# A change to a kernel

A Trainium2 kernel in Tile. Each change is traced through the code before it is run; then its result is given, and at the end why.

## The inputs

From the reference program:

~~~python
D_MODEL = 1024
BATCH = 1
SEQ = 256
DEPTH = 2
GRID_W = 64
CTX_LEN = 256
N_MIXERS = 3
N_LAYERS_A = (DEPTH + 2) // N_MIXERS
N_LAYERS_B = (DEPTH + 1) // N_MIXERS
N_LAYERS_C = DEPTH // N_MIXERS
N_MOD = 6
HEAD_DIM = 64
N_HEADS = D_MODEL // (2 * HEAD_DIM)
V_HEAD_DIM = 2 * HEAD_DIM
Q_BLOCK = 128
ROPE_THETA = 10000.0
D_FF = 4 * D_MODEL
HYENA_EMB_DIM = 33
HYENA_FILTER_ORDER = 64
HYENA_SHORT_WIDTH = 3
HYENA_DECAY_TARGET = 1e-2
HYENA_FAST_DECAY_PCT = 0.3
HYENA_SLOW_DECAY_PCT = 1.5
CONV_WIDTH = 31
NORM_EPS = 1e-6
LN_EPS = 1e-5
DEPTH_2 = 1
MIX = D_MODEL // 2
GM_CHUNK = 128
GM_GROUPS = 4
GM_GW = MIX // GM_GROUPS
CONV_WIDTH_2 = 4
LRU_BLOCKS = 8
LRU_BW = MIX // LRU_BLOCKS
LRU_C = 8.0
N_HEADS_2 = 8
HEAD_DIM_2 = MIX // N_HEADS_2
N_KV = 2
HPG = N_HEADS_2 // N_KV
CMP_LEN = 32
CMP_STRIDE = 16
SLC_LEN = 64
SLC_TOPN = 8
WIN = 512
NSA_Q = N_HEADS_2 * HEAD_DIM_2
NSA_KV = N_KV * HEAD_DIM_2
POOL_WINDOWS = (2, 4, 8, 16)
POOL_GROUPS = len(POOL_WINDOWS)
EPS = 1e-6
def setup_inputs(seed=0):
    out = dict(first_inputs(seed))
    for name, value in second_inputs(seed + 1).items():
        if name != "x":
            out[name + "_2"] = value
    return out
def setup_inputs(seed=0):
    import zlib
    import numpy as np
    out = dict(_drawn_inputs(seed))
    spreads = {}
    factors = {'hy_b_short': 2.827,
     'hy_b_out': 29.431,
     'gm_norm_g_2': 32.541,
     'gm_b_2': 27.744,
     'lru_ba_2': 64.0,
     'lru_bx_2': 51.35,
     'cmp_pe_2': 59.614,
     'pool_scale_2': 22.033,
     'router_b_group_2': 56.104,
     'router_b_expert_2': 42.949,
     'final_norm_g_2': 8.366,
     'attn_subln': 3.244,
     'hy_b_in': 4.776,
     'conv_b_2': 6.045,
     'lru_wa_2': 3.603,
     'norm2_g_2': 8.0}
    for name, (base, spread) in spreads.items():
        noise = np.random.default_rng([zlib.crc32(name.encode()), seed]).standard_normal(out[name].shape)
        drawn = base * np.exp(spread * noise) if base else spread * noise
        out[name] = jnp.asarray(drawn.astype(out[name].dtype))
    for name, factor in factors.items():
        out[name] = (out[name] * factor).astype(out[name].dtype)
    return out
~~~

## The kernel

This version passes the check below. Parts that the changes do not touch are left out, as marked.

~~~python
import math
from contextlib import ExitStack
import numpy as np
import concourse.bass as bass
import concourse.tile as tile
from concourse import mybir
from concourse._compat import with_exitstack
F32 = mybir.dt.float32
F32R = mybir.dt.float32r
BF16 = mybir.dt.bfloat16
I32 = mybir.dt.int32
AF = mybir.ActivationFunctionType
ALU = mybir.AluOpType
AX = mybir.AxisListType
PSUM = bass.MemoryType.PSUM
D = 1024
# ... lines 17 to 22 stand in the diff
    p = np.arange(128)
    t = np.arange(256)
    out = {}
    inv = (10000.0 ** (-np.arange(16, dtype=f64) / 16)).astype(np.float32).astype(f64)
# ... lines 27 to 33 left out
    th = 2 * np.pi / 512 * (k + 0.5)
    fwd = np.outer(t, th)
# ... lines 36 to 39 left out
    out["idft"] = np.concatenate([rows(c.T / 256), rows(s.T / 256)], 1)
# ... lines 41 to 50 left out
    out["cvalid"] = ok.any(1).astype(f64).reshape(2, 128).T
# ... lines 52 to 68 left out
    ww = (np.float32(2.0 * math.pi) * t.astype(np.float32) / np.float32(256)).astype(np.float32)
    f = np.linspace(1e-4, 15, 16, dtype=np.float32)
    fw = (f[:, None] * ww[None, :]).astype(np.float32).astype(f64)
# ... lines 72 to 79 left out
    cols, at = [], {}
    o = 0
    for name, v in out.items():
        v = np.ascontiguousarray(v, dtype=np.float32)
        at[name] = (o, v.shape[1])
        o += v.shape[1]
        cols.append(v)
    return np.ascontiguousarray(np.concatenate(cols, 1)), at
_CONST, _AT = _host_consts()
class Kernel:
    def __init__(self, ctx, tc, a, cst, out, dbg=None):
        self.tc, self.nc, self.a, self.cst, self.out = tc, tc.nc, a, cst, out
        self.dbg = dbg or {}
        P = lambda name, bufs, **kw: ctx.enter_context(tc.tile_pool(name=name, bufs=bufs, **kw))
        self.cp = P("cp", 1)
        self.sp = P("sp", 4)
        self.raw_st = ExitStack()
        self.rawp = self.raw_st.enter_context(self.pool("rawp", 3, side="right"))
        self.hip = P("hip", 5)
        self.lop = P("lop", 5)
        self.acc = P("acc", 2, space=PSUM)
        self.psp = P("psp", 4, space=PSUM)
# ... lines 102 to 107 stand in the diff
        return self.psp.tile([128, 512], F32, name="ps")
    def c_dram(self, name, p=128):
        o, n = _AT[name]
        return self.cst[0:p, o:o + n]
    def const(self, name, p=128, pool=None, eng=None):
        o, n = _AT[name]
        t = (pool or self.cp).tile([128, n], F32, name="c_" + name)
        (eng or self.nc.scalar).dma_start(t[0:p, :], self.cst[0:p, o:o + n])
# ... lines 116 to 123 stand in the diff
            v = v.rearrange("p (a b) -> p a b", a=src.shape[1])
        self.nc.sync.dma_start(v, src)
        return t
    def split(self, hi, lo, src, scale=None):
        nc = self.nc
        if scale is None:
            nc.scalar.activation(hi, src, AF.Copy)
            nc.vector.tensor_sub(lo, src, hi.bitcast(F32))
# ... lines 132 to 139 stand in the diff
        for h in range(2):
            hi = self.hip.tile([128, 1024], F32R, name="whi")
            lo = self.lop.tile([128, 1024], F32R, name="wlo")
            if by == "c":
                v = rv[:, :, h * (b // 2):(h + 1) * (b // 2)]
                n = a
            else:
                v = rv[:, h * (a // 2):(h + 1) * (a // 2), :]
                n = a // 2
            hv, lv = (t.rearrange("p (a b) -> p a b", a=n) for t in (hi, lo))
            self.split(hv, lv, v)
            out.append((hv, lv))
        return out
    def mm3(self, out, lh, ll, rh, rl, start, stop, **kw):
        m = self.nc.tensor.matmul
        m(out, lh, rh, start=start, stop=False, **kw)
        m(out, lh, rl, start=False, stop=False, **kw)
        m(out, ll, rh, start=False, stop=stop, **kw)
    def small(self, n, name, p=128):
        return self.sp.tile([128, n], F32, name=name)
    def rstd(self, ss, n, name, scale=1.0 / D, eps=1e-6):
        r = self.small(n, name + "_r")
        self.nc.gpsimd.tensor_scalar(r, ss, scale, eps, op0=ALU.mult, op1=ALU.add)
        q = self.small(n, name + "_q")
        self.nc.gpsimd.tensor_tensor(q, r, self.mhalf[:, 0:n], op=ALU.pow)
        return q
    def evac(self, out, src):
        self.nc.scalar.activation(out, src, AF.Copy)
# ... lines 168 to 172 left out
    def setup(self):
        nc, a = self.nc, self.a
        cp = self.cp
        r0 = cp.tile([128, 128], F32, name="r0")
        r1 = cp.tile([128, 128], F32, name="r1")
        r2 = cp.tile([128, 128], F32, name="r2")
        for r in (r0, r1, r2):
# ... lines 180 to 184 left out
        self.h = cp.tile([128, 2, D], F32, name="h")
# ... lines 186 to 191 left out
        ident = cp.tile([128, 128], F32, name="ident")
        nc.gpsimd.memset(ident, 1.0)
        nc.gpsimd.affine_select(ident, ident, pattern=[[1, 128]], base=0, channel_multiplier=-1,
                                compare_op=ALU.is_equal, fill=0.0)
        self.ident = ident
        self.ones = cp.tile([128, 128], F32, name="ones")
        nc.vector.memset(self.ones, 1.0)
        self.mhalf = cp.tile([128, 16], F32, name="mhalf")
        nc.vector.memset(self.mhalf, -0.5)
        self.r0, self.r1, self.r2 = r0, r1, r2
        th = cp.tile([16, 128], F32, name="cth")
        nc.scalar.activation(th, r0[0:16, :], AF.Tanh, scale=0.5)
        nc.vector.scalar_tensor_tensor(th, th, 1.0, r0[0:16, :], op0=ALU.add, op1=ALU.mult)
        nc.vector.tensor_scalar(r0[0:16, :], th, 0.5, None, op0=ALU.mult)
        self.k0 = cp.tile([128, 128], F32, name="k0")
        self.k1 = cp.tile([128, 128], F32, name="k1")
        self.k2 = cp.tile([128, 128], F32, name="k2")
        pt = self.ps()
        nc.tensor.transpose(pt[:, 0:128], r0, ident)
        nc.vector.tensor_copy(self.k0, pt[:, 0:128])
    def setup_late(self):
        nc, a = self.nc, self.a
        r1, r2 = self.r1, self.r2
        q = nc.gpsimd
        rw = lambda ap: ap.rearrange("(k p) -> k p", p=128)
        q.dma_start(r1[0:24, :], rw(a["hy_b_in"][0]))
        q.dma_start(r1[24:96, :], a["hy_w_short"][0].rearrange("w (k p) -> (w k) p", p=128))
        q.dma_start(r1[96:120, :], rw(a["hy_b_short"][0]))
        q.dma_start(r2[0:8, :], rw(a["norm1_g_2"][0]))
        q.dma_start(r2[8:24, :], a["conv_w_2"][0].rearrange("w (k p) -> (w k) p", p=128))
        q.dma_start(r2[24:28, :], rw(a["conv_b_2"][0]))
        q.dma_start(r2[28:32, :], rw(a["lru_ba_2"][0]))
# ... lines 224 to 229 stand in the diff
        for r, k in ((r1, self.k1), (r2, self.k2)):
            pt = self.ps()
            nc.tensor.transpose(pt[:, 0:128], r, self.ident)
            nc.vector.tensor_copy(k, pt[:, 0:128])
    def mod_first(self, pool):
        nc, a = self.nc, self.a
        w = a["w_mod"][0].rearrange("(k p) n -> p k n", p=128)
        ps = [self.ps() for _ in range(2)]
        am = [pool.tile([128, D], F32, name=f"am{i}") for i in range(2)]
        for kc in range(8):
            raw = self.raw(w[:, kc, 0:2048])
            for n in range(2):
                nc.tensor.matmul(ps[n][0:2, :], self.k0[:, kc:16:8], raw[:, n * 512:n * 512 + 512],
                                 start=(kc == 0), stop=(kc == 7))
            for i in range(2):
                sc = self.k0[:, 8 * i + kc:8 * i + kc + 1]
                if kc == 0:
                    nc.vector.tensor_scalar(am[i], raw[:, 1024:2048], sc, None, op0=ALU.mult)
                else:
                    nc.vector.scalar_tensor_tensor(am[i], raw[:, 1024:2048], sc, am[i], op0=ALU.mult, op1=ALU.add)
# ... lines 250 to 252 left out
        pt = self.ps()
# ... lines 254 to 257 left out
        for c in range(8):
            nc.tensor.transpose(pt[:, 2 * c:2 * c + 2], m[:, c * 128:c * 128 + 128], self.ident[0:2, 0:2])
        sh, G = [], []
        for i in range(2):
            s = self.cp.tile([128, 8], F32, name=f"sh0_{i}")
            g = self.cp.tile([128, 8], F32, name=f"g0_{i}")
# ... lines 264 to 266 left out
            sh.append(s)
            G.append(g)
        return sh, G
    def mod_gen(self, l, j, gain=None, gate=None):
        nc, a = self.nc, self.a
        acc = self.gp.tile([128, D], F32, name="macc")
        nc.gpsimd.memset(acc, 0.0)
        nc.sync.dma_start(acc[0:1, :], a["b_mod"][l:l + 1, j * D:j * D + D])
        w = a["w_mod"][l].rearrange("(k p) n -> p k n", p=128)
        if gate is not None:
            g = self.gp.tile([128, D], F32, name="gate")
            nc.sync.dma_start(g, self.bcast(l * D, gate, D))
        for k2 in range(4):
            raw = self.raw(w[:, 2 * k2:2 * k2 + 2, j * D:j * D + D])
            for i in range(2):
                k = 2 * k2 + i
                nc.vector.scalar_tensor_tensor(acc, raw[:, i * D:i * D + D], self.k0[:, k:k + 1], acc,
# ... lines 284 to 317 left out
    def side(self, gen):
# ... lines 319 to 330 left out
    def xhat(self, src, x, t):
        nc = self.nc
        ss = self.small(1, "ss")
        nc.scalar.activation(x[:, t], src[:, t], AF.Square, accum_out=ss)
        r = self.rstd(ss, 1, "rs")
        nc.vector.tensor_scalar(x[:, t], src[:, t], r, None, op0=ALU.mult)
# ... lines 337 to 339 left out
    def post(self, acc, t, gate):
# ... lines 341 to 344 left out
        ss = self.small(1, "ssp")
        nc.scalar.activation(junk, y, AF.Square, accum_out=ss)
# ... lines 347 to 349 left out
    def norm_u(self, src, t, G, sh, hi, lo, col=0):
        nc, tr = self.nc, self.tr
        junk = tr.tile([128, D], BF16, name="junk")
        ss = self.small(2, "ss")
# ... lines 354 to 360 left out
        nc.vector.tensor_scalar(dg, self.ident, r, None, op0=ALU.mult)
        cs = slice(col + t * 128, col + t * 128 + 128)
        for q in range(2):
            pt = self.ps()
            for i in range(4):
                kc = 4 * q + i
                nc.tensor.matmul(pt[:, i * 128:i * 128 + 128], src[:, t, kc * 128:kc * 128 + 128], dg, start=True, stop=True)
            for i in range(4):
                kc = 4 * q + i
# ... lines 370 to 383 left out
    def units(self, acc, us, first=False, last=False, tmajor=False):
        order = [(i, t) for t in range(2) for i in range(len(us))] if tmajor else \
            [(i, t) for i in range(len(us)) for t in range(2)]
        for i, t in order:
            hi, lo, wh, wl = us[i]
            ts = slice(t * 128, t * 128 + 128)
            for h in range(2):
                hs = slice(h * 512, h * 512 + 512)
# ... lines 392 to 396 left out
    def proj_t(self, ps, w, hi, lo, cols=slice(0, 256)):
# ... lines 398 to 422 left out
    def diff_attention(self, pool, uhi, ulo):
# ... lines 424 to 434 left out
        lp = pool.tile([128, 2, 64], F32, name="lp", bufs=1)
# ... lines 436 to 438 left out
        nc.vector.tensor_reduce(ls, lp, axis=AX.X, op=ALU.add)
# ... lines 440 to 453 left out
        def project(hp):
# ... lines 455 to 478 left out
            for h in range(2):
                for t in (2, 3, 0, 1):
                    ts = slice(t * 128, t * 128 + 128)
                    for kk in range(4):
                        kc = 4 * h + kk
# ... lines 484 to 489 left out
        def attend(hp, q, k, v, oT):
# ... lines 491 to 530 left out
            ss = self.small(4, "sso")
            on = pool.tile([128, 4, 128], F32, name="on", bufs=1)
# ... lines 533 to 569 left out
    def mlp(self, l, kfp=None):
# ... lines 571 to 573 left out
        with self.pool(f"mlp{l}", 2) as pool:
# ... lines 575 to 585 left out
            hT = {}
            def stage_in(j):
# ... lines 588 to 596 left out
                hi = pool.tile([128, 2, 256], F32R, name="hhi", bufs=3)
                lo = pool.tile([128, 2, 256], F32R, name="hlo", bufs=3)
# ... lines 599 to 618 left out
    def filters(self, pool, kf):
        nc, a, tc = self.nc, self.a, self.tc
        k2 = self.k2
# ... lines 622 to 626 left out
        wo = self.rawp.tile([128, 2048], F32, name="raw")
# ... lines 628 to 654 left out
        draw = self.rawp.tile([128, 2048], F32, name="raw")
# ... lines 656 to 658 left out
        for half in range(2):
# ... lines 660 to 676 left out
            for i, op in ((0, ALU.add), (1, ALU.subtract)):
                x = pool.tile([128, 2, 512], F32, name="fsum")
                nc.vector.tensor_tensor(x, hf, hb, op=op)
                hi = pool.tile([128, 2, 512], F32R, name="fhi")
                lo = pool.tile([128, 2, 512], F32R, name="flo")
# ... lines 682 to 692 left out
    def hyena(self, kf):
# ... lines 694 to 697 left out
        with ExitStack() as st:
# ... lines 699 to 710 left out
            def table(name):
                thi = dp.tile([128, 2, 2, 256], F32R, name=name + "hi")
                tlo = dp.tile([128, 2, 2, 256], F32R, name=name + "lo")
# ... lines 714 to 729 left out
            def vx(half):
                for c2 in range(2):
                    cc = half * 4 + c2 * 2
                    zs = {}
                    for part in (1, 2):
                        ww = self.weight(w[:, :, part * D + cc * 128:part * D + cc * 128 + 256], "c")
# ... lines 736 to 749 left out
            def x0s(c2):
                ww = self.weight(w[:, :, c2 * 256:c2 * 256 + 256], "c")
# ... lines 752 to 755 left out
            def dft(half):
                thi, tlo = tabs["dft"]
                yh, yl = [], []
                cs = slice(half * 512, half * 512 + 512)
                for i in range(2):
                    yh.append(dp.tile([128, 2, 512], F32R, name=f"yh{i}"))
                    yl.append(dp.tile([128, 2, 512], F32R, name=f"yl{i}"))
# ... lines 763 to 778 left out
            def idft(half, y):
                thi, tlo = tabs["idft"]
                yh, yl = y
                res = []
                for c2 in range(2):
# ... lines 784 to 795 left out
                    hi = zp.tile([128, 2, 256], F32R, name="gyh")
                    lo = zp.tile([128, 2, 256], F32R, name="gyl")
                    self.split(hi.rearrange("p a b -> p (a b)"), lo.rearrange("p a b -> p (a b)"), s)
                    res.append((cc, (hi, lo)))
# ... lines 800 to 830 left out
    def hybrid(self):
        nc, a = self.nc, self.a
        k2 = self.k2
# ... lines 834 to 836 left out
        with ExitStack() as st:
            pool = st.enter_context(self.pool("hb"))
            wp = st.enter_context(self.pool("hbw", 2))
# ... lines 840 to 842 left out
            ys = {}
            for b in range(4):
                ys[b] = (pool.tile([128, 4, 256], F32R, name=f"ybh{b}"), pool.tile([128, 4, 256], F32R, name=f"ybl{b}"))
            for t in range(2):
# ... lines 847 to 883 stand in the diff
                    nc.scalar.activation(th, ps, AF.Tanh, scale=0.5)
                    if dp % 2 == 0:
                        wbr = self.weight(wb[b][:, :, dp * 256:dp * 256 + 512], "c")
                    pb = self.ps()
                    yh, yl = ys[b]
# ... lines 889 to 895 left out
                    if n == 0:
                        nc.vector.scalar_tensor_tensor(mg[:, dp], th, 1.0, pb, op0=ALU.add, op1=ALU.mult)
                    else:
                        nc.vector.scalar_tensor_tensor(th, th, 1.0, pb, op0=ALU.add, op1=ALU.mult)
                        nc.vector.tensor_add(mg[:, dp], mg[:, dp], th)
                    if n == 3:
                        mh = ep.tile([128, 2, 256], F32R, name=f"mhi{dp}")
                        ml = ep.tile([128, 2, 256], F32R, name=f"mlo{dp}")
                        self.split(mh.rearrange("p a b -> p (a b)"), ml.rearrange("p a b -> p (a b)"), mg[:, dp], scale=0.5)
# ... lines 905 to 912 left out
            for b in range(4):
                self.dump(f"y{b}h", ys[b][0])
                self.dump(f"y{b}l", ys[b][1])
            for t in range(2):
# ... lines 917 to 923 stand in the diff
        ww = self.weight(w[:, :, col:col + 256], "c")
        ps = self.ps()
        for i in range(2):
            self.proj_t(ps[:, i * 256:i * 256 + 256], ww[i], uhi, ulo)
            self.tick()
        return ps
    def gelu2(self, out, ps, wp):
        nc = self.nc
        s = wp.tile([128, 512], F32, name="g0")
        nc.scalar.activation(s, ps, AF.Square)
# ... lines 934 to 936 left out
        nc.vector.scalar_tensor_tensor(out, s, 1.0, ps, op0=ALU.add, op1=ALU.mult)
    def flat_split(self, y, sl, src, scale=None):
        hi, lo = (t[:, sl, :].rearrange("p a b -> p (a b)") for t in y)
        self.split(hi, lo, src, scale)
    def nsa_in(self, pool):
# ... lines 942 to 944 left out
        ps = [self.ps() for _ in range(2)]
        for k4 in range(2):
            raw = self.raw(w[:, 4 * k4:4 * k4 + 4, 2048:2560])
            for h in range(2):
                whi = self.hip.tile([128, 1024], F32R, name="whi")
                wlo = self.lop.tile([128, 1024], F32R, name="wlo")
                for k in range(2):
                    ks = slice(k * 512, k * 512 + 512)
                    rs = slice(h * 1024 + k * 512, h * 1024 + k * 512 + 512)
                    self.split(whi[:, ks].rearrange("p (c g d) -> p g c d", c=4, g=2),
                               wlo[:, ks].rearrange("p (c g d) -> p g c d", c=4, g=2),
                               raw[:, rs].rearrange("p (g c d) -> p g c d", c=4, g=2))
                for c in range(4):
                    dst = ps[c // 2][:, (c % 2) * 256:(c % 2) * 256 + 256]
                    for k in range(2):
                        lh, ll = (x[:, k * 512 + c * 128:k * 512 + c * 128 + 128] for x in (whi, wlo))
                        kc = 4 * k4 + 2 * h + k
                        self.mm3(dst, lh, ll, uhi[:, kc, :], ulo[:, kc, :], start=(kc == 0 and c % 2 == 0),
                                 stop=(kc == 7), skip_group_check=True)
# ... lines 964 to 966 left out
        for i in range(3):
            t = pool.tile([128, 2, 256], F32, name=f"kv{i}")
            ps = self.hproj(2560 + 256 * i)
            self.evac(t.rearrange("p a b -> p (a b)"), ps)
            kv.append(t)
        return qT, kv
    def nsa(self, pool, wp, y, qT, kv):
        nc, a = self.nc, self.a
        w, uhi, ulo = self.hb
        ident = self.ident
# ... lines 977 to 979 left out
        src = a["cmp_pe_2"][0].rearrange("c l d -> (c l) d")
# ... lines 981 to 991 left out
        pt = self.ps()
# ... lines 993 to 997 left out
        for c in range(2):
            w1 = self.rawp.tile([128, 2048], F32, name="raw")
# ... lines 1000 to 1002 left out
            src = kv[0][:, c, :].rearrange("p (n l) -> p n l", l=16)
# ... lines 1004 to 1021 left out
        hs, xs = hid[:, :, 0:15], x[:, :, 0:15]
        nc.scalar.activation(hs, hv, AF.Square)
        nc.vector.tensor_scalar(hs, hs, 0.044715, 1.0, op0=ALU.mult, op1=ALU.add)
        nc.vector.tensor_mul(hs, hs, hv)
        nc.scalar.activation(hs, hs, AF.Tanh, scale=GELU_C)
        nc.vector.scalar_tensor_tensor(hs, hs, 1.0, hv, op0=ALU.add, op1=ALU.mult)
        nc.vector.tensor_scalar(xs, hs, 0.5, None, op0=ALU.mult)
# ... lines 1029 to 1139 left out
        def values(c, g, eT):
# ... lines 1141 to 1148 left out
            hs = slice((j % 2) * 64, (j % 2) * 64 + 64)
# ... lines 1150 to 1175 left out
    def lru(self, pool, wp, y):
        nc, a = self.nc, self.a
        k2 = self.k2
# ... lines 1179 to 1198 left out
        for nm in ("lru_wa_2", "lru_wx_2"):
            t = pool.tile([128, 4, 128], F32, name="bd" + nm[4:6])
            nc.gpsimd.memset(t, 0.0)
            src = a[nm][0].rearrange("(c b) i j -> b i c j", b=2)
# ... lines 1203 to 1209 left out
                wt = pool.tile([128, 2, 256], F32, name="lw")
# ... lines 1211 to 1264 left out
    def gmlp(self, pool, wp, y):
# ... lines 1266 to 1275 left out
        for i in range(2):
            ww = self.weight(w[:, :, 512 + i * 256:768 + i * 256], "k")
            for h in range(2):
                for t in range(2):
                    for kk in range(4):
                        kc = 4 * h + kk
# ... lines 1282 to 1288 left out
        def rest():
            ss = self.small(2, "vss")
# ... lines 1291 to 1294 left out
            pt = self.psp.tile([128, 4, 128], F32, name="ps")
# ... lines 1296 to 1304 left out
            for c2 in range(2):
# ... lines 1306 to 1314 left out
                nc.vector.tensor_add(mx.rearrange("p (g t s) -> p g t s", g=2, t=2), pt.rearrange("p (g t s) -> p g t s", g=2, t=2),
                                     gb[:, 2 * c2:2 * c2 + 2, None, :].to_broadcast([128, 2, 2, 128]))
# ... lines 1317 to 1319 left out
        gen = self.side(rest())
        for c2 in range(2):
# ... lines 1322 to 1324 left out
            ug.append(g)
        return gen
    def pool_mixer(self, pool, wp, y):
        nc, a = self.nc, self.a
        k2 = self.k2
# ... lines 1330 to 1333 left out
        xs = []
        def rest():
            for g in range(4):
                x = xs[g]
                cur = x
                for k in range(g + 1):
                    d = 1 << k
                    nxt = wp.tile([128, Z + 256], F32, name="pls", bufs=3)
                    nc.vector.tensor_add(nxt[:, d:], cur[:, d:], cur[:, 0:Z + 256 - d])
                    if k < g:
                        nc.vector.memset(nxt[:, 0:d], 0.0)
                    cur = nxt
                pl = wp.tile([128, 256], F32, name="plp")
                nc.vector.tensor_mul(pl, cur[:, Z:], icnt[:, g * 256:g * 256 + 256])
                nc.vector.tensor_sub(pl, pl, x[:, Z:])
                yield
                pt = self.ps()
                nc.tensor.matmul(pt[:, 0:256], pw[:, g, :], pl, start=True, stop=True)
                self.split(y[0][:, g, :], y[1][:, g, :], pt[:, 0:256], scale=k2[:, 40 + g:41 + g])
                yield
        for c2 in range(2):
            ps = self.hproj(3352 + c2 * 256)
            for i in range(2):
                x = pool.tile([128, Z + 256], F32, name=f"plx{2 * c2 + i}")
                nc.gpsimd.memset(x[:, 0:Z], 0.0)
# ... lines 1359 to 1369 stand in the diff
        tlo = pool.tile([128, 2, D], F32R, name="tlo")
        tri = self.const("tri_lt", pool=pool)
        iota = self.const("iota", pool=pool)
        fold = self.const("fold", pool=pool)
        first = self.const("first", pool=pool)
        ident = self.ident
        sel = pool.tile([128, 2, 16], F32, name="sel")
        comb = pool.tile([128, 2, 16], F32, name="comb")
        slot = pool.tile([128, 2, 16], F32, name="slot")
# ... lines 1379 to 1412 stand in the diff
            def top(src, nm):
                m, o, q = T("m" + nm), T("o" + nm, 4), T("q" + nm)
                V.tensor_reduce(m, src, axis=AX.X, op=ALU.max)
                V.tensor_tensor(o, src, b4(m), op=ALU.is_equal)
                V.tensor_mul(o, o, fb)
                V.tensor_reduce(q, o, axis=AX.X, op=ALU.max)
                V.tensor_tensor(o, o, b4(q), op=ALU.is_equal)
                return m, o
            gm, go = top(gl, "g")
            ge, gw = T("ge", 4), T("gw")
            V.tensor_sub(ge, gl, b4(gm))
            nc.scalar.activation(ge, ge, AF.Exp)
            V.tensor_reduce(gw, ge, axis=AX.X, op=ALU.add)
            V.reciprocal(gw, gw)
            ig, tm = T("ig", 4), T("tm", 4, 4)
            V.tensor_mul(tm, el.rearrange("p t (g e) -> p t e g", g=4), go[:, :, None, :].to_broadcast([128, 2, 4, 4]))
            V.tensor_reduce(ig, tm, axis=AX.X, op=ALU.add)
            m1, o1 = top(ig, "1")
            i2 = T("i2", 4)
            V.scalar_tensor_tensor(i2, o1, -3e38, ig, op0=ALU.mult, op1=ALU.add)
            m2, o2 = top(i2, "2")
            e2, p1, p2 = T("e2"), T("p1"), T("p2")
            V.tensor_sub(e2, m2, m1)
            nc.scalar.activation(e2, e2, AF.Exp)
            V.tensor_scalar(p1, e2, 1.0, None, op0=ALU.add)
            V.reciprocal(p1, p1)
            V.tensor_mul(p1, p1, gw)
            V.tensor_mul(p2, p1, e2)
            cw, se = T("cw", 4), T("se", 4)
            V.tensor_mul(cw, o1, b4(p1))
            V.tensor_mul(i2, o2, b4(p2))
            V.tensor_add(cw, cw, i2)
            V.tensor_add(se, o1, o2)
            for dst, src in ((comb, cw), (sel, se)):
# ... lines 1447 to 1452 stand in the diff
            nc.tensor.matmul(pn[:, 16:32], self.ones, sel[:, 0], start=False, stop=True)
            nc.tensor.matmul(pn[:, 32:48], self.ones, sel[:, 0], start=True, stop=False)
            nc.tensor.matmul(pn[:, 32:48], self.ones, sel[:, 1], start=False, stop=True)
            sf = slot.rearrange("p t n -> p (t n)")
            V.scalar_tensor_tensor(sf, pn[:, 0:32], 1.0, sel.rearrange("p t n -> p (t n)"), op0=ALU.add, op1=ALU.mult)
            V.tensor_scalar(sf, sf, -1.0, None, op0=ALU.add)
            mxc = T("mxc")[:, 0:1]
            V.tensor_reduce(mxc, pn[:, 32:48], axis=AX.X, op=ALU.max)
            over = pool.tile([128, 1], I32, name="over")
            V.tensor_scalar(over, mxc, 64.5, None, op0=ALU.is_gt)
        self.dump("comb", comb)
# ... lines 1464 to 1478 stand in the diff
        self.moe_down(wp, prev[1], prev[2], prev[0] % 4, prev[3], yacc, False, True)
        for t in range(2):
            hv = self.h[:, t].rearrange("p (a b) -> p a b", a=2)
            nc.vector.tensor_add(hv, hv, yacc[t])
        rv = nc.values_load(over[0:1, 0:1], min_val=0, max_val=1)
        with tc.If(rv > 0):
            with tc.For_i(0, 16, 1) as e:
                yacc = self.new_acc()
                view = lambda n: a[n][0, bass.ds(e, 1)].rearrange("o (k p) n -> p (o k) n", p=128)
                wv = [view(n) for n in ("moe_w_gate_2", "moe_w_up_2", "moe_w_down_2")]
                for off in (64, 128, 192):
                    xs = self.moe_gather(wp, [(slot[:, :, 0:1], comb[:, :, 0:1])], off)
                    hid = self.moe_up(wp, xs, 0, wv)
                    self.moe_down(wp, hid, xs, 0, wv, yacc, off == 64, off == 192)
# ... lines 1493 to 1499 left out
        st.close()
    def moe_gather(self, wp, sc, off):
        nc = self.nc
        thi, tlo, iota, fold, slot, comb = self.moe_t
        n = len(sc)
        P = wp.tile([128, 2, n, 2, 64], F32R, name="P", bufs=1)
        for i, (s, c) in enumerate(sc):
# ... lines 1507 to 1513 left out
        for k2 in range(4):
            pt = self.psp.tile([128, 2, n, 64], F32, name="ps")
            for j in range(2):
                k = 2 * k2 + j
                ks = slice(k * 128, k * 128 + 128)
                m = 0
                for src in (thi, tlo):
                    for t in range(2):
                        nc.tensor.matmul(pt[:, j], src[:, t, ks], P[:, t, :, 0, :], start=(m == 0), stop=(m == 3))
                        m += 1
            for j in range(2):
                k = 2 * k2 + j
                self.split(x[:, :, k, 0, :], x[:, :, k, 1, :], pt[:, j])
        PT, CW = [], []
        for i, (s, c) in enumerate(sc):
            pt = self.ps()
            Pf = [P[:, t, i].bitcast(F32).rearrange("p a b -> p (a b)") for t in range(2)]
            for t in range(2):
                nc.tensor.transpose(pt[:, t * 128:t * 128 + 128], Pf[t], self.ident)
# ... lines 1533 to 1538 left out
            PT.append(pT)
            CW.append(cw)
        return x, PT, CW
    def moe_up(self, wp, xs, i, w):
        nc = self.nc
        fold = self.moe_t[3]
        x = xs[0]
        gs = []
# ... lines 1547 to 1553 stand in the diff
                        lh = x[:, i, k].rearrange("p a b -> p (a b)")
                        nc.tensor.matmul(ps, lh, ww[h][0][:, kk, :], start=(k == 0), stop=False)
                        nc.tensor.matmul(ps, lh, ww[h][1][:, kk, :], start=False, stop=(k == 7))
            g = wp.tile([128, 512], F32, name=f"gu{n}")
            self.evac(g, ps)
            gs.append(g)
        pf = self.psp.tile([128, 2, 4, 64], F32, name="ps")
        for n in range(2):
            for f in range(4):
                nc.tensor.matmul(pf[:, n, f, :], gs[n][:, f * 128:f * 128 + 128], fold, start=True, stop=True)
        th = wp.tile([128, 4, 64], F32, name="th")
# ... lines 1565 to 1585 stand in the diff
            for t in range(2):
                lt = PT[i][:, t * 128:t * 128 + 128]
                nc.tensor.matmul(yacc[t][:, h], lt, yh, start=first, stop=False)
                nc.tensor.matmul(yacc[t][:, h], lt, yl, start=False, stop=last)
    def final(self):
        nc = self.nc
        with self.pool("fin") as px:
            g = px.tile([128, D], F32, name="fg")
            nc.scalar.dma_start(g, self.bcast(0, self.a["final_norm_g_2"], D))
# ... lines 1595 to 1602 stand in the diff
        with self.pool("gp", 2) as gp:
            self.gp = gp
            self.layer0()
            self.setup_late()
            with self.pool("kfp") as kfp:
                kf = self.mlp(0, kfp)
                self.hyena(kf)
# ... lines 1610 to 1615 stand in the diff
    Kernel(ctx, tc, a, cst, out, dbg).build()
_INS = ['x', 'c', 'ctx', 'c_ctx', 'w_mod', 'b_mod', 'norm_mix_pre', 'norm_mix_post', 'norm_mlp_pre', 'norm_mlp_post',
        'w_mlp_in', 'w_mlp_out', 'attn_w_qkv', 'attn_w_out', 'attn_lambda', 'attn_subln', 'hy_w_in', 'hy_b_in',
# ... lines 1619 to 1621 left out
        'cmp_w2_2', 'pool_w_2', 'pool_scale_2', 'w_branch_2', 'w_out_2', 'norm2_g_2', 'router_w_group_2',
        'router_b_group_2', 'router_w_expert_2', 'router_b_expert_2', 'moe_w_gate_2', 'moe_w_up_2', 'moe_w_down_2',
        'final_norm_g_2']
def kernel(**inputs):
# ... lines 1626 to 1635 left out
    out = nc.dram_tensor("out", (1, S, D), F32, kind="ExternalOutput").ap()
# ... lines 1637 to 1640 left out
~~~

## The check

Each version is built for the chip and then run in the instruction-level simulator with its race detector on. The run must end, and the outputs must be finite and agree with the reference within bounds. A version can fail by a data race, a semaphore race, a deadlock, NaN or inf, wrong values, a read of memory that it has not written, or a refusal by the build. The simulator fills memory that was never written with NaN and refuses most reads of bytes that still belong to an earlier tile. Tile gives a tile its slot at its first write; tiles of one tag take their slots in the order in which the code first writes them, while other ready work may be reordered; a deadlock over slots is found when the kernel is built.

## Change 1, to the kernel above

~~~diff
--- before.py
+++ after.py
@@ -17,6 +17,7 @@
 S = 256
 NEG = -1e30
 BG = (1, 1)
+NPRE = 5
 GELU_C = math.sqrt(2.0 / math.pi)
 def _host_consts():
     f64 = np.float64
@@ -102,6 +103,8 @@
         self.mod = {}
         self.bgq = []
         self.sides = []
+        self.npre = None
+        self.fetched = []
     def pool(self, name, bufs=1, side=None):
         return self.tc.tile_pool(name=name, bufs=bufs, reuse_waits="tile", side=side)
     def ps(self, name="ps"):
@@ -116,8 +119,14 @@
         return t
     def bcast(self, ap1d_off, tensor, n):
         return bass.AP(tensor=tensor.tensor, offset=tensor.offset + ap1d_off, ap=[[0, 128], [1, n]])
+    def raw_tile(self):
+        p = self.rawp
+        if self.npre is not None:
+            p = self.pre if self.npre % (NPRE + 3) < NPRE else self.rawp
+            self.npre += 1
+        return p.tile([128, 2048], F32, name="raw")
     def raw(self, src, b=None):
-        t = self.rawp.tile([128, 2048], F32, name="raw")
+        t = self.raw_tile()
         n = src.shape[1] * (src.shape[2] if len(src.shape) == 3 else 1)
         v = t[:, 0:n]
         if len(src.shape) == 3:
@@ -132,8 +141,8 @@
         else:
             nc.scalar.activation(hi, src, AF.Copy, scale=scale)
             nc.vector.scalar_tensor_tensor(lo, src, scale, hi.bitcast(F32), op0=ALU.mult, op1=ALU.subtract)
-    def weight(self, src, by):
-        raw = self.raw(src)
+    def weight(self, src, by, raw=None):
+        raw = self.raw(src) if raw is None else raw
         a, b = src.shape[1], src.shape[2]
         rv = raw.rearrange("p (a b) -> p a b", a=a)
         out = []
@@ -224,6 +233,7 @@
         q.dma_start(r2[32:36, :], rw(a["lru_bx_2"][0]))
         q.dma_start(r2[36:40, :], rw(a["lru_lambda_2"][0]))
         q.dma_start(r2[40:44, :], rw(a["pool_scale_2"][0]))
+        q.dma_start(r2[48:56, :], rw(a["norm2_g_2"][0]))
         q.dma_start(r2[44:45, 0:64], a["hy_filt_b1"])
         q.dma_start(r2[45:46, 0:64], a["hy_filt_freq"])
         q.dma_start(r2[46:48, 0:64], a["hy_filt_b2"][0])
@@ -847,37 +857,39 @@
                 self.norm_u(self.h, t, k2[:, 0:8], None, uhi, ulo)
             self.tr_st.close()
             self.hb = (w, uhi, ulo)
+            self.router_load()
             s_nsa = ExitStack()
-            np_ = s_nsa.enter_context(self.pool("nsa"))
-            nw = s_nsa.enter_context(self.pool("nsaw", 2))
+            np_ = s_nsa.enter_context(self.pool("nsa", side="right"))
+            nw = s_nsa.enter_context(self.pool("nsaw", 2, side="right"))
             qT, kv = self.nsa_in(np_)
             nsa = self.side(self.nsa(np_, nw, ys[2], qT, kv))
             s_pl = ExitStack()
-            plp = s_pl.enter_context(self.pool("pl", side="right"))
-            plw = s_pl.enter_context(self.pool("plw", 2, side="right"))
+            plp = s_pl.enter_context(self.pool("pl"))
+            plw = s_pl.enter_context(self.pool("plw", 2))
             pl = self.pool_mixer(plp, plw, ys[3])
             s_gm = ExitStack()
             gmp = s_gm.enter_context(self.pool("gm"))
             gm = self.gmlp(gmp, wp, ys[0])
             self.finish(pl)
-            s_pl.close()
-            s_lru = ExitStack()
-            lp = s_lru.enter_context(self.pool("lru", side="right"))
-            lw = s_lru.enter_context(self.pool("lruw", 2, side="right"))
-            lru = self.lru(lp, lw, ys[1])
             self.finish(gm)
             s_gm.close()
+            s_pl.close()
             s_mg = ExitStack()
             mp = s_mg.enter_context(self.pool("mg"))
             mg = mp.tile([128, 4, 512], F32, name="merged")
-            hi = lo = None
+            s_lru = ExitStack()
+            lp = s_lru.enter_context(self.pool("lru"))
+            lw = s_lru.enter_context(self.pool("lruw", 2))
+            lru = self.lru(lp, lw, ys[1])
             for n, b in enumerate((3, 0, 1, 2)):
                 if b == 1:
                     self.finish(lru)
                     s_lru.close()
                 if b == 2:
                     self.finish(nsa)
-                    ep = s_mg.enter_context(self.pool("mge", side="right"))
+                    s_nsa.close()
+                    ep = s_mg.enter_context(self.pool("mge"))
+                    self.moe_prefetch()
                 for dp in range(4):
                     ps = self.hproj(3864 + b * D + dp * 256)
                     th = mp.tile([128, 512], F32, name="mgth", bufs=2)
@@ -917,7 +929,6 @@
                 hv = self.h[:, t].rearrange("p (a b) -> p a b", a=2)
                 nc.vector.tensor_add(hv, hv, acc[t])
             s_mg.close()
-            s_nsa.close()
         self.dump("h4", self.h)
     def hproj(self, col):
         w, uhi, ulo = self.hb
@@ -1359,11 +1370,30 @@
                 nc.scalar.activation(x[:, Z:], ps[:, i * 256:i * 256 + 256], AF.Copy)
                 xs.append(x)
         return self.side(rest())
+    def moe_prefetch(self):
+        self.pre = self.raw_st.enter_context(self.pool("pre", NPRE, side="right"))
+        self.npre = 0
+        srcs = [self.moe_weights(e)[n][:, 4 * h:4 * h + 4, :] for e in range(2) for n in range(2) for h in range(2)]
+        self.fetched = [self.raw(x) for x in srcs[0:NPRE]]
+        self.npre = None
+    def fetch(self):
+        return self.fetched.pop(0) if self.fetched else None
+    def router_load(self):
+        nc, a = self.nc, self.a
+        self.wr = wr = self.cp.tile([128, 8, 20], F32, name="wr")
+        nc.scalar.dma_start(wr[:, :, 0:4], a["router_w_group_2"][0].rearrange("(k p) n -> p k n", p=128))
+        nc.scalar.dma_start(wr[:, :, 4:20], a["router_w_expert_2"][0].rearrange("(k p) n -> p k n", p=128))
+        self.br = br = self.cp.tile([128, 20], F32, name="br")
+        nc.scalar.dma_start(br[:, 0:4], self.bcast(0, a["router_b_group_2"], 4))
+        nc.scalar.dma_start(br[:, 4:20], self.bcast(0, a["router_b_expert_2"], 16))
+        nc.vector.tensor_mul(wr, wr, self.k2[:, 48:56, None].to_broadcast([128, 8, 20]))
+    def moe_weights(self, e):
+        a = self.a
+        return [a[n][0, e].rearrange("(k p) n -> p k n", p=128) for n in ("moe_w_gate_2", "moe_w_up_2", "moe_w_down_2")]
     def moe(self):
         nc, a, tc = self.nc, self.a, self.tc
-        self.raw_st.close()
         st = ExitStack()
-        self.rawp = st.enter_context(self.pool("rawm", 5, side="right"))
+        self.npre = NPRE
         pool = st.enter_context(self.pool("moe"))
         wp = st.enter_context(self.pool("moew", 2))
         thi = pool.tile([128, 2, D], F32R, name="thi")
@@ -1379,34 +1409,32 @@
         with self.pool("moex") as px:
             gbc = px.tile([128, D], F32, name="gbc")
             nc.scalar.dma_start(gbc, self.bcast(0, a["norm2_g_2"], D))
-            wr = px.tile([128, 8, 20], F32, name="wr")
-            nc.scalar.dma_start(wr[:, :, 0:4], a["router_w_group_2"][0].rearrange("(k p) n -> p k n", p=128))
-            nc.scalar.dma_start(wr[:, :, 4:20], a["router_w_expert_2"][0].rearrange("(k p) n -> p k n", p=128))
-            br = px.tile([128, 20], F32, name="br")
-            nc.scalar.dma_start(br[:, 0:4], self.bcast(0, a["router_b_group_2"], 4))
-            nc.scalar.dma_start(br[:, 4:20], self.bcast(0, a["router_b_expert_2"], 16))
-            x = px.tile([128, 2, D], F32, name="xh")
-            tT = px.tile([128, 8, 256], F32, name="tT")
-            for t in range(2):
-                self.xhat(self.h, x, t)
-                nc.vector.tensor_mul(x[:, t], x[:, t], gbc)
+            V = nc.vector
+            wr, br = self.wr, self.br
+            hT = px.tile([128, 8, 256], F32, name="hT")
+            pr = self.ps()
+            lg = px.tile([128, 2, 20], F32, name="r_lg")
+            rs = []
+            for t in range(2):
+                x = px.tile([128, D], F32, name="xh")
+                ss = self.small(1, "ss")
+                nc.scalar.activation(x, self.h[:, t], AF.Square, accum_out=ss)
+                rs.append(self.rstd(ss, 1, "rs"))
                 for q in range(2):
                     pt = self.ps()
                     for i in range(4):
                         kc = 4 * q + i
-                        nc.tensor.transpose(pt[:, i * 128:i * 128 + 128], x[:, t, kc * 128:kc * 128 + 128], ident)
-                    self.evac(tT[:, 4 * q:4 * q + 4, t * 128:t * 128 + 128], pt.rearrange("p (a b) -> p a b", a=4))
-            pr = self.ps()
-            for t in range(2):
+                        nc.tensor.transpose(pt[:, i * 128:i * 128 + 128], self.h[:, t, kc * 128:kc * 128 + 128], ident)
+                    dst = hT[:, 4 * q:4 * q + 4, t * 128:t * 128 + 128]
+                    if q:
+                        V.tensor_copy(dst, pt.rearrange("p (a b) -> p a b", a=4))
+                    else:
+                        self.evac(dst, pt.rearrange("p (a b) -> p a b", a=4))
                 for kc in range(8):
-                    nc.tensor.matmul(pr[:, t * 20:t * 20 + 20], tT[:, kc, t * 128:t * 128 + 128], wr[:, kc, :],
+                    nc.tensor.matmul(pr[:, t * 20:t * 20 + 20], hT[:, kc, t * 128:t * 128 + 128], wr[:, kc, :],
                                      start=(kc == 0), stop=(kc == 7))
-            for t in range(2):
-                self.split(thi[:, t], tlo[:, t], x[:, t])
+                V.scalar_tensor_tensor(lg[:, t], pr[:, t * 20:t * 20 + 20], rs[t], br, op0=ALU.mult, op1=ALU.add)
             T = lambda n, *s: px.tile([128, 2] + list(s), F32, name="r_" + n)
-            V = nc.vector
-            lg = T("lg", 20)
-            V.tensor_add(lg, pr[:, 0:40].rearrange("p (t n) -> p t n", t=2), br[:, None, :].to_broadcast([128, 2, 20]))
             gl, el = lg[:, :, 0:4], lg[:, :, 4:20]
             b4 = lambda m: m[:, :, None].to_broadcast([128, 2, 4])
             fb = first[:, None, :].to_broadcast([128, 2, 4])
@@ -1447,6 +1475,10 @@
                 for t in range(2):
                     V.tensor_mul(dst[:, t].rearrange("p (g e) -> p g e", g=4), go[:, t, :, None].to_broadcast([128, 4, 4]),
                                  src[:, t, None, :].to_broadcast([128, 4, 4]))
+            for t in range(2):
+                x = px.tile([128, D], F32, name="xh")
+                V.scalar_tensor_tensor(x, self.h[:, t], rs[t], gbc, op0=ALU.mult, op1=ALU.mult)
+                self.split(thi[:, t], tlo[:, t], x)
             pn = self.ps()
             nc.tensor.matmul(pn[:, 0:16], tri, sel[:, 0], start=True, stop=True)
             nc.tensor.matmul(pn[:, 16:32], tri, sel[:, 1], start=True, stop=False)
@@ -1464,15 +1496,11 @@
         self.dump("slot", slot)
         yacc = self.new_acc()
         self.moe_t = (thi, tlo, iota, fold, slot, comb)
-        def wviews(e):
-            return (a["moe_w_gate_2"][0, e].rearrange("(k p) n -> p k n", p=128),
-                    a["moe_w_up_2"][0, e].rearrange("(k p) n -> p k n", p=128),
-                    a["moe_w_down_2"][0, e].rearrange("(k p) n -> p k n", p=128))
         prev = None
         for e in range(16):
             if e % 4 == 0:
                 xs = self.moe_gather(wp, [(slot[:, :, i:i + 1], comb[:, :, i:i + 1]) for i in range(e, e + 4)], 0)
-            cur = (e, self.moe_up(wp, xs, e % 4, wviews(e)), xs, wviews(e))
+            cur = (e, self.moe_up(wp, xs, e % 4, self.moe_weights(e)), xs, self.moe_weights(e))
             if prev is not None:
                 self.moe_down(wp, prev[1], prev[2], prev[0] % 4, prev[3], yacc, prev[0] == 0, False)
             prev = cur
@@ -1547,7 +1575,7 @@
         for n in range(2):
             ps = self.ps()
             for h4 in range(2):
-                ww = self.weight(w[n][:, 4 * h4:4 * h4 + 4, :], "k")
+                ww = self.weight(w[n][:, 4 * h4:4 * h4 + 4, :], "k", self.fetch())
                 for h in range(2):
                     for kk in range(2):
                         k = 4 * h4 + 2 * h + kk
@@ -1565,21 +1593,24 @@
         nc.scalar.activation(th, pf[:, 0], AF.Tanh, scale=0.5)
         nc.vector.scalar_tensor_tensor(th, th, 1.0, pf[:, 0], op0=ALU.add, op1=ALU.mult)
         nc.vector.tensor_mul(th, th, pf[:, 1])
-        hT = wp.tile([128, 4, 2, 64], F32R, name="hT")
-        self.split(hT[:, :, 0, :], hT[:, :, 1, :], th)
+        hT = wp.tile([128, 2, 2, 64], F32R, name="hT")
+        self.split(hT[:, :, 0, :], hT[:, :, 1, :], th[:, 0:2])
         return hT, th
     def moe_down(self, wp, hid, xs, i, w, yacc, first, last):
         nc = self.nc
         hT, th = hid
         x, PT, CW = xs
-        wd = [x for h in range(2) for x in self.weight(w[2][:, 2 * h:2 * h + 2, :], "k")]
+        wd = self.weight(w[2][:, 0:2, :], "k", self.fetch())
+        raw = (self.fetch() or self.raw(w[2][:, 2:4, :])).rearrange("p (a b) -> p a b", a=2)
         for h in range(2):
             hs = slice(h * 512, h * 512 + 512)
             ps = self.ps()
-            for k in range(4):
+            for k in range(2):
                 lh = hT[:, k].rearrange("p a b -> p (a b)")
                 nc.tensor.matmul(ps, lh, wd[k][0][:, 0, hs], start=(k == 0), stop=False)
-                nc.tensor.matmul(ps, lh, wd[k][1][:, 0, hs], start=False, stop=(k == 3))
+                nc.tensor.matmul(ps, lh, wd[k][1][:, 0, hs], start=False, stop=(k == 1))
+            for k in range(2, 4):
+                nc.tensor.matmul(ps[0:64, :], th[:, k], raw[:, k - 2, hs], start=False, stop=(k == 3), skip_group_check=True)
             yh = wp.tile([128, 512], F32R, name="yeh")
             yl = wp.tile([128, 512], F32R, name="yel")
             self.split(yh, yl, ps, scale=CW[i])
@@ -1595,8 +1626,10 @@
             x = px.tile([128, 2, D], F32, name="xh")
             o = self.out[0].rearrange("(t p) d -> p t d", p=128)
             for t in range(2):
-                self.xhat(self.h, x, t)
-                nc.vector.tensor_mul(x[:, t], x[:, t], g)
+                ss = self.small(1, "ss")
+                nc.scalar.activation(x[:, t], self.h[:, t], AF.Square, accum_out=ss)
+                r = self.rstd(ss, 1, "rs")
+                nc.vector.scalar_tensor_tensor(x[:, t], self.h[:, t], r, g, op0=ALU.mult, op1=ALU.mult)
                 nc.sync.dma_start(o[:, t], x[:, t])
     def build(self):
         self.setup()
@@ -1610,6 +1643,7 @@
             self.mlp(1)
         self.hybrid()
         self.moe()
+        self.raw_st.close()
         self.final()
 @with_exitstack
 def tile_kernel(ctx, tc, a, cst, out, dbg=None):
~~~

### Trace

1. Hunks in order.
- `NPRE = 5`, `self.npre`, `self.fetched`: Python state.
- `raw_tile`: tag "raw" in pool `pre` or `rawp`; 2048 F32 is 8 KiB.
- `weight`: optional given raw tile.
- `setup_late`: r2 rows 48:56, hence k2 columns 48:56.
- `hybrid`: nsa pools to the right; pl, lru and mge pools to the left; closes moved; prefetch at b == 2.
- `moe_prefetch`, `fetch`, `router_load`, `moe_weights`: pool `pre`, five tiles; wr and br in cp.
- `moe`: raw pool kept; router on unnormalised h; thi/tlo formed later.
- `moe_up`: fetched raws, hT halved to [128, 2, 2, 64].
- `moe_down`: k 2, 3 as plain F32 matmuls on th and raw.
- `final`: fused normalisation. `build`: `raw_st.close()` after moe.

2. Does `k2[:, 48:56]` hold the gain? `rw` turns 1024 values into [8, 128], so r2[48+k, p] is g[128k+p], and the transpose gives k2[p, 48+k]. Printed neighbours end at row 47 (`r2[46:48, 0:64]`). `wr` has the same (k p) order, and `tensor_mul(wr, wr, self.k2[:, 48:56, None]...)` multiplies row k of partition p by the right gain. `setup_late` precedes `hybrid` in `build`, so the columns exist. Both operands are SBUF F32 from partition 0, and each part of wr and br has its DMA: columns 0:4 and 4:20.

3. Pool nesting. Right: rawp, nsa, nsaw; `s_nsa.close()` comes after `finish(nsa)` and before `moe_prefetch` opens `pre`. Left: hb, hbw, pl, plw, gm; gm closes, then pl; then mg, lru, lruw; lru closes at b == 1, and mge opens at b == 2 above mg. `s_mg.close()` drops mge, then mg. Each side is last-in, first-out. `raw_st` holds rawp then pre and closes after moe has closed its own stack. Lines 840-842 could open something on a side; they are unseen.

4. Is a closed pool still read? nsa's output goes to ys[2], in pool hb. lru finishes before its close and writes ys[1]. The gmlp and pool generators are finished before `s_gm.close()` and `s_pl.close()`. `pre` takes over nsa bytes, and Tile makes the waits for such reuse. Prefetch DMAs on the sync queue may wait for nsa's last readers, but nsa was fully emitted before them, so no nsa load lies behind them.

5. Does `hi = lo = None` matter? The printed loop uses mh, ml, yh, yl; lines 889-895 and 905-912 are left out.

6. Order of fetched weights. The list is e0 gate h0, h1, e0 up h0, h1, e1 gate h0, then cut at five. Trip e=0: `moe_up` pops four in the order n, h4; `prev` is None, so no `moe_down`. Trip e=1: n=0, h4=0 pops the fifth, which is e1 gate h0; the next `fetch()` gives None and `raw` loads. Only then does `moe_down` for e=0 run, with an empty list. All match. The last `moe_down`, for e=15, likewise loads its own.

7. Rotation. Prefetch counts 0..4, all `% 8 < 5`, so five `pre` slots. `npre = None` sends later hybrid raws to rawp. moe starts at 5: rawp for 5, 6, 7, then 8 % 8 = 0 returns to `pre` slot 0, held by e0 gate h0, whose splits come long before. One `moe_up` plus one `moe_down` takes six raws. A directly multiplied raw is freed by PE matmuls of the same `moe_down`, which depend on no later DMA. In the For_i body, three offsets take 18 raws with `fetched` empty; no cycle appears there.

8. Router by trip. t=0: Square writes xh as junk with `accum_out=ss`; moex has one slot, and xh is free after that write. Four transposes fill pt from self.h, twice; ACT evacuates q=0 and DVE q=1, into disjoint parts of hT. Eight matmuls make pr[:, 0:20]. STT reads pr (one PSUM input), scalar rs[0] and br in SBUF: legal, one PSUM tensor. t=1 fills 20:40 with `start=True`.

Does that start destroy columns 0:20? The Trainium skill's page on PSUM says the flag clears bits over the bank, not data, and the first group is complete. Nor can DVE collide with PE on that bank: Tile serialises same-bank accesses within a tensor.

9. Value: (h·(g∘W))·r + b equals the old ((h·r·g)·W) + b up to rounding. A flip of a near tie in `top` would need a tiny margin; nothing printed suggests one.

10. Slots in moe. "ss", "rs_r" and "rs_q" have four slots each; two rs_q stay live till the later loop, and nothing between allocates that tag. pr receives its ps slot at its first write, after two pt tiles; four slots suffice. The later xh tiles are each written by STT, read by `split`, and freed. thi and tlo are ready before `moe_gather`, and gbc is still inside `with`.

11. `moe_down` shapes. `w[2][:, 0:2, :]` is [128, 2, 1024]; by "k" each half is [128, 1, 1024], so wd has two entries and wd[k][0][:, 0, hs] is [128, 512]. hT[:, k] is 128 columns, hi then lo: rows 0-63 and 64-127. raw viewed as [128, 2, 1024] gives raw[:, k-2, hs] for k = 2, 3; th[:, k] is [128, 64], result rows 0:64. Both operands are F32, as `mod_first` also multiplies at 512 columns.

12. Does the late pair add or overwrite? `start=True` at k=0 covers all 128 rows × 512 columns and sets the bits. The stop at k=1 closes the group formally, yet the PSUM page says last_mm behaves as 0x0, so the matmuls without start add. `skip_group_check=True` is on exactly those that reopen. Rows 64-127 keep lo·W for k 0, 1. CW scales both halves and PT sums them, as hi+lo needs. The scale of th equals that of hT, split from the same th.

13. th lifetime. Tag th has two slots; th(0) is read in `moe_down`(0), emitted after `moe_up`(1) and before `moe_up`(2), which takes its slot. No cycle. th is complete after its two multiplies, before any read.

14. Space. The raw share during moe grows from 40 to 64 KiB; px loses about 4 KiB net and two hT slots save 2 KiB. Visible parts: raw 64, hip and lop 40, h 8, thi/tlo 16, P 4, gu 8, yeh/yel 8, th/hT 4, gbc/hT/xh 16. That makes 168 KiB; x and pT (lines 1507-1513, 1533-1538) are not visible, and of cp only h is counted. For n=4, x is 16 KiB a slot, so 184 with one slot and 200 with two, before pT, cp and small tiles. The total cannot be formed, and stays the chief open risk. In the merge, nsa is gone when `pre`'s 40 KiB arrives.

15. `final`: Square writes x[:, t], then STT overwrites it with h·r·g and the DMA follows; all tracked.

16. Weighing: no access lacks a writer, order or legal operand in the printed lines. The riskiest new access is the F32 accumulation into `ps[0:64, :]` after a stop, closed by `start=False` onto bits set at k=0. Forecast: a pass, with a refusal for space the leading alternative.

Verdict before the run: it passes the check (chance of passing: 75 in 100).

### Result

The version passed the check.

## Why change 1 passed

A near version deadlocked:

~~~text
DeadlockException: Deadlock detected!
Tile raw_10651 (needed by I-10652, InstDMACopy from kernel.py::134) is waiting for a slot of tag 'raw' (without tag= or offset=, a tile's tag is its name) of pool 'pre' (bufs=5); all of that tag's slots are held by raw_10503, raw_10505, raw_10507, raw_10509, raw_10511.
Tile raw_11551 (needed by I-11552, InstDMACopy from kernel.py::134) is waiting for a slot of tag 'raw' (without tag= or offset=, a tile's tag is its name) of pool 'rawp' (bufs=3); all of that tag's slots are held by raw_10889, raw_10981, raw_11415.
If the tiles on a line above must be live at the same time, raise bufs= for their tag or give some of them another tag.
[cut]
~~~

From that version to this one (the hunks that bear on the fault; 4 others are left out):

~~~diff
--- before.py
+++ after.py
@@ -104,5 +104,5 @@
         self.bgq = []
         self.sides = []
-        self.pre = None
+        self.npre = None
         self.fetched = []
     def pool(self, name, bufs=1, side=None):
@@ -121,8 +121,8 @@
         return bass.AP(tensor=tensor.tensor, offset=tensor.offset + ap1d_off, ap=[[0, 128], [1, n]])
     def raw_tile(self):
-        if self.pre is None:
-            return self.rawp.tile([128, 2048], F32, name="raw")
-        self.npre += 1
-        p = self.pre if self.npre % (NPRE + 3) < NPRE else self.rawp
+        p = self.rawp
+        if self.npre is not None:
+            p = self.pre if self.npre % (NPRE + 3) < NPRE else self.rawp
+            self.npre += 1
         return p.tile([128, 2048], F32, name="raw")
     def raw(self, src, b=None):
@@ -1372,8 +1373,19 @@
     def moe_prefetch(self):
         self.pre = self.raw_st.enter_context(self.pool("pre", NPRE, side="right"))
-        self.npre = -1
-        w = self.moe_weights(0)
-        srcs = [w[n][:, m * h:m * h + m, :] for n, m in enumerate((4, 4, 2)) for h in range(2)]
+        self.npre = 0
+        srcs = [self.moe_weights(e)[n][:, 4 * h:4 * h + 4, :] for e in range(2) for n in range(2) for h in range(2)]
         self.fetched = [self.raw(x) for x in srcs[0:NPRE]]
+        self.npre = None
+    def fetch(self):
+        return self.fetched.pop(0) if self.fetched else None
+    def router_load(self):
+        nc, a = self.nc, self.a
+        self.wr = wr = self.cp.tile([128, 8, 20], F32, name="wr")
+        nc.scalar.dma_start(wr[:, :, 0:4], a["router_w_group_2"][0].rearrange("(k p) n -> p k n", p=128))
+        nc.scalar.dma_start(wr[:, :, 4:20], a["router_w_expert_2"][0].rearrange("(k p) n -> p k n", p=128))
+        self.br = br = self.cp.tile([128, 20], F32, name="br")
+        nc.scalar.dma_start(br[:, 0:4], self.bcast(0, a["router_b_group_2"], 4))
+        nc.scalar.dma_start(br[:, 4:20], self.bcast(0, a["router_b_expert_2"], 16))
+        nc.vector.tensor_mul(wr, wr, self.k2[:, 48:56, None].to_broadcast([128, 8, 20]))
     def moe_weights(self, e):
         a = self.a
@@ -1382,4 +1394,5 @@
         nc, a, tc = self.nc, self.a, self.tc
         st = ExitStack()
+        self.npre = NPRE
         pool = st.enter_context(self.pool("moe"))
         wp = st.enter_context(self.pool("moew", 2))
~~~

The place most likely to break is who may use the five `pre` slots between `moe_prefetch` and `moe`. The prefetch runs at `b == 2`, before that branch's `hproj` and `weight` loads. Its five tiles are read only in `moe_up`. Any hybrid load sent to `pre` would need a slot freed only by code written after it.

`self.npre = None` at the end of `moe_prefetch` keeps this right. `raw_tile` then takes `rawp`, and `self.npre = NPRE` in `moe` restarts the rotation at 5.

The near version tested `self.pre is None`, which stays false after the prefetch. It started at -1, so the prefetch took counts 0 to 4 and the next loads 5, 6, 7 from `rawp`; count 8 went to `pre`. The message shows this: raw_10651 waits on `pre`, held by the evenly spaced raw_10503 to raw_10511, likely the prefetched five. Their splits likely cannot run early because `whi` and `wlo` slots are given in code order, behind the hybrid weights. The `rawp` line, raw_11551, is likely the same blockage further on.

The deciding rule, that a tile waits for a slot of its tag whose holders must first be released, comes from the message; the routing comes from the code. Tile found the deadlock while building, so nothing reached a chip.

The trace in hindsight. The forecast was right. Step 7 decided it: "`npre = None` sends later hybrid raws to rawp", and its count of 5, 6, 7, then 8 back to slot 0 recounts correctly. Step 6, with five fetched tiles in consumption order, also holds.



Step 14's parts sum to 168, and 184 or 200 with `x`; its total rested on left-out lines, and the pass settles that space suffices. Step 3 left lines 840-842 open and step 5 the left-out loop lines; the pass settles both for this build. Step 9 on near ties was a judgement; the pass settles it for the tested inputs only. The reopened accumulation of step 12 passed in the simulator; a chip run is not run.

To carry over. When a change prefetches tiles into a pool before other code that loads through the same helper, count which pool each later load takes until the prefetched tiles are read. A load placed before those readers must not rotate into the slots they hold when the readers cannot run ahead of it, as here, likely, where `whi` and `wlo` slots are given in code order.
